# A change to a kernel

A Trainium2 kernel in Tile. Each change is traced through the code before it is run; then its result is given, and at the end why.

## The inputs

From the reference program:

~~~python
D_MODEL = 1024
BATCH = 1
SEQ = 1024
DEPTH = 1
DEC_BATCH = 8
DEC_SEQ = 1
PAST_LEN = 1024
PAGE_SIZE = 128
RW_HEADS = 8
RW_HEAD_DIM = 64
RW_WIDTH = RW_HEADS * RW_HEAD_DIM
DECAY_LORA = 64
AAA_LORA = 64
GATE_LORA = 128
RW_COLS = 3 * RW_WIDTH + DECAY_LORA + AAA_LORA + GATE_LORA
RW_SPLITS = (RW_WIDTH, 2 * RW_WIDTH, 3 * RW_WIDTH, 3 * RW_WIDTH + DECAY_LORA,
             3 * RW_WIDTH + DECAY_LORA + AAA_LORA)
GN_EPS = 64e-5
SWA_HEADS = 8
SWA_KV_HEADS = 2
SWA_GROUPS = SWA_HEADS // SWA_KV_HEADS
SWA_HEAD_DIM = 64
SWA_Q = SWA_HEADS * SWA_HEAD_DIM
SWA_KV = SWA_KV_HEADS * SWA_HEAD_DIM
WINDOW = 128
BLOCK = 128
ROPE_THETA = 500000.0
ROPE_DIM = SWA_HEAD_DIM // 4
MEM_LEN = 256
MEM_HEADS = 4
MEM_HEAD_DIM = 128
MEM_WIDTH = MEM_HEADS * MEM_HEAD_DIM
N_BRANCH = 3
D_FF = 4 * D_MODEL
NORM_EPS = 1e-5
IN_COLS = RW_COLS + SWA_Q + 2 * SWA_KV + MEM_WIDTH + N_BRANCH * D_MODEL
kernel_name = 'hybrid_rwkv7_swa_sink_memxattn_decode_step'
F32 = jnp.float32
~~~

The reference program's inputs, by name, type and shape:

~~~text
x_prompt: float32 [1, 1024, 1024]
x_sample: float32 [8, 1, 1024]
state_rwkv: float32 [1, 8, 8, 64, 64]
state_rwkv_shift: float32 [1, 8, 1792]
cache_swa_k: float32 [1, 8, 128, 2, 64]
cache_swa_v: float32 [1, 8, 128, 2, 64]
cache_mem_k: float32 [1, 8, 256, 4, 128]
cache_mem_v: float32 [1, 8, 256, 4, 128]
mem_prompt: float32 [1, 256, 1024]
norm_mix: float32 [1, 1024]
w_in: float32 [1, 1024, 6144]
rw_mu: float32 [1, 1792]
rw_w0: float32 [1, 512]
rw_w2: float32 [1, 64, 512]
rw_a0: float32 [1, 512]
rw_a2: float32 [1, 64, 512]
rw_g2: float32 [1, 128, 512]
rw_k_k: float32 [1, 512]
rw_k_a: float32 [1, 512]
rw_r_k: float32 [1, 8, 64]
rw_ln_w: float32 [1, 512]
rw_ln_b: float32 [1, 512]
q_norm: float32 [1, 64]
k_norm: float32 [1, 64]
swa_sinks: float32 [1, 8]
mem_norm: float32 [1, 1024]
w_mem_kv: float32 [1, 1024, 1024]
xq_norm: float32 [1, 128]
xk_norm: float32 [1, 128]
w_br_a: float32 [1, 512, 1024]
w_br_b: float32 [1, 512, 1024]
w_br_c: float32 [1, 512, 1024]
w_out: float32 [1, 1024, 1024]
norm_ffn: float32 [1, 1024]
w_up: float32 [1, 1024, 4096]
w_down: float32 [1, 4096, 1024]
~~~

## The kernel

This version passes the check below. Parts that the changes do not touch are left out, as marked.

~~~python
from contextlib import ExitStack
import numpy as np
import concourse.bass as bass
import concourse.tile as tile
from concourse import mybir
from concourse._compat import with_exitstack
F32 = mybir.dt.float32
F32R = mybir.dt.float32r
I32 = mybir.dt.int32
AF = mybir.ActivationFunctionType
ALU = mybir.AluOpType
AX = mybir.AxisListType
PSUM = bass.MemoryType.PSUM
DRAM = bass.MemoryType.DRAM
P = 128
T = 1024
NS = 8
NT = T + NS
D = 1024
KT = D // P
GR = [(0, 384), (384, 384), (768, 264)]
TT = [(i * P, P) for i in range(8)] + [(T, NS)]
# ... lines 23 to 25 left out
CH = 64
NC_ = T // CH
NEG = -1.0e30
HALF_E = 0.3032653298563167
# ... lines 30 to 33 left out
C_MU, C_W0, C_A0, C_KK, C_KA, C_RK, C_LW, C_LB, C_FN, C_QN, C_KN, C_XN, C_N = (
    0, 14, 18, 22, 26, 30, 34, 38, 42, 50, 51, 52, 53)
def consts():
    ident = np.eye(P, dtype=np.float32)
# ... lines 38 to 41 left out
    gmask = np.concatenate([half, half], axis=0)
# ... lines 43 to 47 left out
    hsel = np.zeros((P, 2), np.float32)
    hsel[:64, 0] = 1.0
    hsel[64:, 1] = 1.0
    bd = np.zeros((P, P), np.float32)
# ... lines 52 to 56 left out
    cs, sn = np.cos(ang).astype(np.float32), np.sin(ang).astype(np.float32)
# ... lines 58 to 64 left out
    xinit = np.zeros((P, 8, 32), np.float32)
# ... lines 66 to 78 left out
def tile_step(ctx, tc, I, O):
    nc = tc.nc
    V, A, G, PE, SY = nc.vector, nc.scalar, nc.gpsimd, nc.tensor, nc.sync
    cnt = [0]
    def mark(n):
        if MARK is not None:
            MARK.append((n, nc.get_next_instruction_name()))
    def mk(pool, tag, shape, dt=F32, bufs=1):
        cnt[0] += 1
        return pool.tile(list(shape), dt, name=f"{tag}_{cnt[0]}", tag=tag, bufs=bufs)
    cp = ctx.enter_context(tc.tile_pool(name="cp", bufs=1, reuse_waits="tile"))
    ring = ctx.enter_context(tc.tile_pool(name="ring", bufs=1, reuse_waits="tile"))
# ... lines 91 to 93 left out
    dr = ctx.enter_context(tc.tile_pool(name="dr", bufs=1, space=DRAM))
    def mm_bank(shape=(P, 512)):
        return mk(pm, "mm", shape, bufs=3)
    def sm_bank(shape=(P, 512)):
        return mk(pm, "sm", shape, bufs=3)
    def cp_bank(shape=(P, 512)):
        return mk(pm, "cp", shape, bufs=2)
# ... lines 101 to 105 left out
    def rsqrt(v, y, t):
        V.tensor_scalar(y.bitcast(I32), v.bitcast(I32), 1, None, op0=ALU.logical_shift_right)
        V.tensor_scalar(y.bitcast(I32), y.bitcast(I32), -1.0, MAGIC, op0=ALU.mult, op1=ALU.add)
        for _ in range(3):
            V.tensor_tensor(t, y, y, ALU.mult)
            V.scalar_tensor_tensor(t, t, -0.5, v, ALU.mult, ALU.mult)
            V.scalar_tensor_tensor(y, t, 1.5, y, ALU.add, ALU.mult)
# ... lines 113 to 117 left out
    ident = const("c_ident", [P, P])
# ... lines 119 to 137 left out
    def wpiece(src, a, n, pool=None, tag="w", hbufs=2, eng=V):
        st = mk(ring, "wst", [P, a, n], F32, 2)
# ... lines 140 to 148 left out
    def dense(out, ws, xs, first=True, last=True):
        n = len(ws)
        for k in range(n):
# ... lines 152 to 154 left out
            end = PE.matmul(out, lhsT=wl, rhs=xh, start=False, stop=last and k == n - 1)
# ... lines 156 to 161 left out
    sp = start.enter_context(tc.tile_pool(name="start", bufs=1, reuse_waits="tile"))
    def norm_tile(pool, xt, rows, gain, on_act, put, bufs=3):
# ... lines 164 to 186 left out
    for i, (c0, n) in enumerate(TT):
        xt = mk(sp, "xin", [P, D], F32, 9)
# ... lines 189 to 194 left out
    for i, (c0, n) in enumerate(TT):
# ... lines 196 to 205 left out
    def col(c):
        return pv[:, c:c + 1]
    hsel = const("c_hsel", [P, 2])
    evs = [None, None]
    def slices(c0, evac):
        if not hold and evs[0] is not None:
            hold.append((evs[0],))
        w = wpiece(w_in[:, :, c0:c0 + P], KT, P, eng=G)
        for g, (s, n) in enumerate(GR):
            b = mm_bank([P, n])
            for ks in (range(0, 3), range(3, 6), range(6, KT)):
                dense(b, [(w[0][:, k], w[1][:, k]) for k in ks], [(h[g][0][:, k], h[g][1][:, k]) for k in ks],
                      first=ks[0] == 0, last=ks[-1] == KT - 1)
                if ks[-1] == KT - 1:
                    op = evac(g, s, n, b)
                yield
        evs[:] = evs[1], op
    def flush(gen):
        for _ in gen:
# ... lines 225 to 238 stand in the diff
        for q in range(2):
            b = (sm_bank, cp_bank)[q]([P, 4, P])
            for k in range(4):
                PE.transpose(b[:, k, :n], xt[:n, (4 * q + k) * P:(4 * q + k + 1) * P], ident[:n, :n])
            A.activation(xr[:, 4 * q:4 * q + 4, :n], b[:, :, :n], AF.Copy)
        G.dma_start(xT_d[:, :, c0:c0 + n].rearrange("k p n -> p k n"), xr[:, :, :n])
    start.close()
    gate_d = mk(dr, "gate", [24, P, NT])
    mark('gatedef')
    todo = list(range(24))
    def gate():
        mark('gates')
        i = todo.pop(0)
        def evac(g, s, w, b):
            gt = mk(hp, "gt", [P, w], F32, 2)
            op = A.activation(gt, b, AF.Tanh, scale=0.5)
            G.dma_start(gate_d[i, :, s:s + w], gt)
            return op
        for _ in slices(G0 + i * P, evac):
            yield
            mark('gates')
    def gates(n):
        for _ in range(min(n, len(todo))):
            flush(gate())
    mark('rwinit')
    oa_d = mk(dr, "oa", [4, P, NT])
    zs_d = mk(dr, "zs", [12, P, NT])
    a_d = mk(dr, "amat", [8, 16, 2, 32, 32])
    x_d = mk(dr, "xmat", [8, 16, 2, 32, 32])
    svec_d = mk(dr, "svec", [6, NS, 512])
    ys_d = mk(dr, "ysmp", [NS, 512])
    rw, rwa = ExitStack(), ExitStack()
    ra = rwa.enter_context(tc.tile_pool(name="rwkva", bufs=1, reuse_waits="tile"))
    rk = rw.enter_context(tc.tile_pool(name="rwkvk", bufs=1, side="right", reuse_waits="tile"))
# ... lines 273 to 279 left out
    gmask = mk(rk, "gmask", [P, P])
    SY.dma_start(gmask, I["c_gmask"])
    bd = mk(rk, "bd", [P, P])
    SY.dma_start(bd, I["c_bd"])
    xinit = mk(ra, "xinit", [P, 8, 32])
    SY.dma_start(xinit, I["c_xinit"])
    wa = mk(ra, "wa", [P, 512])
    SY.dma_start(wa[0:64], I["rw_w2"][0])
    SY.dma_start(wa[64:128], I["rw_a2"][0])
    g2 = mk(rk, "g2", [P, 512])
    SY.dma_start(g2, I["rw_g2"][0])
    hw0 = mk(rk, "hw0", [P, 12])
    V.tensor_scalar(hw0[:, 0:8], pv[:, C_W0:C_W0 + 8], 0.5, None, op0=ALU.mult)
    V.tensor_scalar(hw0[:, 8:12], pv[:, C_KA:C_KA + 4], -1.0, 1.0, op0=ALU.mult, op1=ALU.add)
    one64 = mk(rk, "one64", [P, CH])
    V.memset(one64, 1.0)
    bvs = mk(cp, "bvs", [P, 4, NS])
    gs = mk(cp, "gs", [P, 4, NS])
    states = [[mk(rk, f"st{j}{i}", [P, P]) for i in range(2)] for j in range(4)]
    for j in range(4):
        for i in range(2):
            G.memset(states[j][i], 0.0)
    def rw_proj(mt, out):
        z = mk(ra, "z", [P, NT + 1])
# ... lines 304 to 306 left out
        yield from slices(mt * P, evac)
        G.tensor_copy(zl[:, :, mt], z[:, T:T + 9])
        V.tensor_tensor(out[:, 0:T], z[:, 0:T], z[:, 1:T + 1], ALU.subtract)
        V.tensor_tensor(out[:, T:NT], shT[:, :, mt], z[:, T + 1:NT + 1], ALU.subtract)
        V.scalar_tensor_tensor(out, out, col(C_MU + mt), z[:, 1:NT + 1], ALU.mult, ALU.add)
    mark('lora proj')
    wd = mk(ra, "wd", [P, NT])
    flush(rw_proj(12, wd))
    A.activation(wd[0:64], wd[0:64], AF.Tanh)
    sg = mk(rk, "sg", [P, NT])
    flush(rw_proj(13, sg))
    A.activation(sg, sg, AF.Tanh, scale=0.5)
    V.tensor_scalar(sg, sg, 0.5, 0.5, op0=ALU.mult, op1=ALU.add)
# ... lines 320 to 326 stand in the diff
            SY.dma_start(zs_d[mt], zs)
    flush(pair_proj(0))
    mark('mem')
    mem_ = ExitStack()
    sp = mem_.enter_context(tc.tile_pool(name="mem", bufs=1, side="right", reuse_waits="tile"))
    def put_mem(t):
        def put(b, q):
            o = (slice(None), slice(4 * q, 4 * q + 4), slice(t * P, t * P + P))
            A.activation(hm[0][o], b, AF.Copy)
            V.tensor_tensor(hm[1][o], b, hm[0][o].bitcast(F32), ALU.subtract)
        return put
    gmem = mk(sp, "gmem", [P, D])
    SY.dma_start(gmem, I["mem_norm"][0].partition_broadcast(P))
    hm = (mk(sp, "hmh", [P, KT, 256], F32R), mk(sp, "hml", [P, KT, 256], F32R))
    for t in range(2):
        xt = mk(sp, "xin", [P, D], F32, 2)
        SY.dma_start(xt, I["mem_prompt"][0, t * P:(t + 1) * P, :])
        norm_tile(sp, xt, P, gmem, t == 0, put_mem(t), 2)
# ... lines 345 to 349 left out
    for hf in range(2):
        bb = [mm_bank(), mm_bank()]
        for kp in range(4):
            w = wpiece(wkv[:, 2 * kp:2 * kp + 2, hf * 512:hf * 512 + 512], 2, 512)
            for mt in range(2):
                ms = slice(mt * P, mt * P + P)
                dense(bb[mt], [(hm[0][:, 2 * kp + k, ms], hm[1][:, 2 * kp + k, ms]) for k in range(2)],
                      [(w[0][:, k], w[1][:, k]) for k in range(2)], first=kp == 0, last=kp == 3)
        for mt in range(2):
            if hf == 0:
                sq = mk(sp, "msq", [P, 4, P])
                A.activation(sq, bb[mt].rearrange("p (a b) -> p a b", a=4), AF.Square)
                ss = mk(sp, "mss", [P, 3, 4])
                V.tensor_reduce(ss[:, 0], sq, AX.X, ALU.add)
                V.tensor_scalar(ss[:, 0], ss[:, 0], 1.0 / P, 1e-5, op0=ALU.mult, op1=ALU.add)
                rsqrt(ss[:, 0], ss[:, 1], ss[:, 2])
                mkn = mk(sp, "mkn", [P, 4, P], F32, 2)
                V.tensor_tensor(mkn, bb[mt].rearrange("p (a b) -> p a b", a=4),
                                ss[:, 1].unsqueeze(2).to_broadcast([P, 4, P]), ALU.mult)
                V.tensor_tensor(mkn, mkn, xkg.unsqueeze(1).to_broadcast([P, 4, P]), ALU.mult)
                G.dma_start(O[6][0, 0, mt * P:(mt + 1) * P], mkn)
                G.dma_start(mk_d[mt], mkn)
            else:
                mvt = mk(sp, "mvt", [P, 512], F32, 2)
                A.activation(mvt, bb[mt], AF.Copy)
# ... lines 375 to 608 stand in the diff
    xs_d = mk(dr, "xsd", [NS, 512])
    ms_ = ExitStack()
    xa = ms_.enter_context(tc.tile_pool(name="xatta", bufs=1, reuse_waits="tile"))
    xs, xsqs = mk(xa, "xs", [P, NS, 4]), mk(xa, "xsqs", [P, NS, 4])
    def xhead(hd):
        mark(f'X{hd}')
        xg = mk(xa, "xg", [P, NT])
        xsq = mk(xa, "xsq", [P, NT])
        xh, xl = mk(xa, "xh", [P, NT], F32R, 4), mk(xa, "xl", [P, NT], F32R, 4)
        def evac(g, s, n, b):
            A.activation(xsq[:, s:s + n], b, AF.Square)
            return A.activation(xg[:, s:s + n], b, AF.Copy, scale=col(C_XN))
        in_proj(X0 + hd * P, evac)
        A.activation(xh, xg, AF.Copy)
        V.tensor_tensor(xl, xg, xh.bitcast(F32), ALU.subtract)
        G.tensor_copy(xs[:, :, hd], xg[:, T:NT])
        G.tensor_copy(xsqs[:, :, hd], xsq[:, T:NT])
        sb = sm_bank([P, 8])
        for i in range(8):
            PE.matmul(sb[:, i:i + 1], lhsT=xsq[:, i * P:(i + 1) * P], rhs=ones, start=True, stop=True)
        sn = mk(xa, "xsn", [P, 4, 8], F32, 4)
        V.tensor_scalar(sn[:, 0], sb, 1.0 / P, 1e-5, op0=ALU.mult, op1=ALU.add)
        rsqrt(sn[:, 0], sn[:, 1], sn[:, 2])
        V.tensor_scalar(sn[:, 1], sn[:, 1], P ** -0.5, None, op0=ALU.mult)
# ... lines 633 to 643 stand in the diff
    zlt = mk(rp, "zlt", [9 * NRT, P])
    V.tensor_copy(zlt, b)
    G.dma_start(O[3].rearrange("a b (t p) -> (a b t) p", p=P), zlt[0:NRT])
    G.dma_start(O[9].rearrange("a b (t p) -> (a b t) p", p=P), zlt[NRT:])
    rw.close()
    smp_ = ExitStack()
    xm = smp_.enter_context(tc.tile_pool(name="xsmp", bufs=1, side="right", reuse_waits="tile"))
    xp = ms_.enter_context(tc.tile_pool(name="xattb", bufs=1, side="right", reuse_waits="tile"))
    def xunit(hd, u, xh, xl, sn):
        mark(f'XA{hd}')
        b = cp_bank([P, 2, 256])
        for a in range(2):
            ts = slice((2 * u + a) * P, (2 * u + a + 1) * P)
            pins[0] = dense(b[:, a], [(xh[:, ts], xl[:, ts])], [(mkT[0][:, hd], mkT[1][:, hd])])
        mx = mk(xp, "mx", [P, 4, 2], F32, 6)
        pins[1] = V.tensor_reduce(mx[:, 0], b, AX.X, ALU.max)
        V.tensor_tensor(mx[:, 1], mx[:, 0], sn[:, 3, 2 * u:2 * u + 2], ALU.mult)
        e = mk(xp, "e", [P, 2, 256], F32, 5)
        for a in range(2):
            A.activation(e[:, a], b[:, a], AF.Exp, bias=mx[:, 1, a:a + 1], scale=sn[:, 1, 2 * u + a:2 * u + a + 1],
# ... lines 664 to 670 left out
        for mt in range(2):
# ... lines 672 to 685 left out
    def skewed(units, lag=(0, 1, 2)):
# ... lines 687 to 700 left out
    for mt in range(2):
# ... lines 702 to 713 left out
    def rwkv_sample():
# ... lines 715 to 751 left out
        Y = mk(xm, "kc", [NS, 512], F32, 5)
        SY.dma_start(Y, ys_d)
        st = mk(xm, "gst", [NS, 8, 6])
        ag = mk(xm, "gag", [NS, 8, 2])
# ... lines 756 to 758 left out
        vv = mk(xm, "gvv", [NS, 3, 8])
        V.tensor_scalar(vv[:, 0], ag[:, :, 1], 64e-5, None, op0=ALU.add)
        rsqrt(vv[:, 0], vv[:, 1], vv[:, 2])
        for i in range(8):
            ys = Y[:, i * 64:i * 64 + 64]
# ... lines 764 to 781 left out
    def xsample():
# ... lines 783 to 788 left out
        sb = sm_bank([32, 1])
        PE.matmul(sb, lhsT=xsqs.rearrange("p b h -> p (b h)"), rhs=ones, start=True, stop=True)
        sv = mk(xm, "xssv", [32, 8])
# ... lines 792 to 814 left out
        for mt in range(2):
# ... lines 816 to 820 left out
        A.activation(es, b, AF.Exp, bias=sv[:, 4:5], scale=sv[:, 1:2], accum_out=sv[:, 5:6])
# ... lines 822 to 826 left out
        for mt in range(2):
# ... lines 828 to 846 left out
    def both():
        r, x = rwkv_sample(), xsample()
        for _ in r:
# ... lines 850 to 853 left out
        for _ in x:
# ... lines 855 to 867 left out
    bp = sw.enter_context(tc.tile_pool(name="swab", bufs=1, side="right", reuse_waits="tile"))
# ... lines 869 to 883 left out
        for hh in (0, 64):
# ... lines 885 to 889 left out
    def head_norm(sq, ntile, post):
        sb = sm_bank([P, 9, 2])
        for i, (c0, n) in enumerate(TT[:ntile]):
            PE.matmul(sb[:n, i], lhsT=sq[:, c0:c0 + n], rhs=hsel, start=True, stop=True)
        sn = mk(bp, "sn", [P, 3, 9, 2], F32, 2)
# ... lines 895 to 906 left out
    sn = head_norm(ksq, 9, 1.0)
    for q in range(3):
        tl = TT[4 * q:4 * q + 4]
        c0, n = tl[0][0], sum(w for _, w in tl)
# ... lines 911 to 952 left out
    for i, nm in enumerate(("cache_swa_k", "cache_swa_v")):
# ... lines 954 to 957 left out
    def qtile(j):
# ... lines 959 to 965 left out
        sn = head_norm(qsq, 8, 0.125)
# ... lines 967 to 1025 left out
    def qunits():
        tiles = [qtile(0)]
        for j in range(4):
            if j < 3:
                tiles.append(qtile(j + 1))
            else:
                flush(smp)
                swe.close()
                ep.append(early.enter_context(tc.tile_pool(name="branch", bufs=1, reuse_waits="tile")))
# ... lines 1035 to 1098 left out
        A.activation(s, s, AF.Exp, bias=rw_[:, 5:6], accum_out=rw_[:, 6:7])
# ... lines 1100 to 1139 left out
    def split_out(pool, d, x=""):
        oh, ol = [mk(pool, f"o{c}{x}", [P, 4, NT], F32R) for c in "hl"]
        for j in range(4):
            mark('split')
            st = mk(ring, "wst", [P, NT], F32, 2)
# ... lines 1145 to 1163 left out
    for i, (d, nm, gi) in enumerate(((oc_d, "w_br_c", 16), (oa_d, "w_br_a", 0), (ob_d, "w_br_b", 8))):
# ... lines 1165 to 1190 left out
    def sbuf(name, side=None):
        st = ctx.enter_context(ExitStack())
        return st, st.enter_context(tc.tile_pool(name=name, bufs=1, side=side, reuse_waits="tile"))
    pz = ctx.enter_context(tc.tile_pool(name="pz", bufs=1, space=PSUM))
    cb = [sbuf("cb0")[1], None]
    pp = sbuf("pp")[1]
# ... lines 1197 to 1200 left out
    def parts(t):
# ... lines 1202 to 1246 left out
    def second_norm(p):
# ... lines 1248 to 1252 left out
        sn = mk(wo1, "sn", [N3, 3, 6], F32, 2)
# ... lines 1254 to 1287 left out
    for _ in out_pass(0):
# ... lines 1289 to 1294 left out
    for _ in norm:
# ... lines 1296 to 1310 left out
    def stream(units, load, block, keys, done, slots, lead=None, after=None):
# ... lines 1312 to 1341 left out
        def fill():
            while at[0] < len(seq) and seq[at[0]][0] in raw and free:
                u, i = seq[at[0]]
                at[0] += 1
                if i == 5:
                    add(u, 5, (1, 0), (1, 1), ALU.add)
                    add(u, 6, ws[u, 5], (0, 0), ALU.subtract)
                    add(u, 3, (0, 1), ws[u, 6], ALU.subtract)
                elif i == 7:
                    add(u, 7, (0, 0), (1, 0), ALU.subtract)
                x = {1: (0, 0), 2: (0, 1), 4: (1, 1)}.get(i)
                x = ws[u, i] if x is None else x
                sl = free.pop(0)
                t = mk(sl[0], sl[1], [P, 2, len(keys(u)), P], F32R, sl[2])
                for (hi, v), (lo, _) in zip(segs(t[:, 0], u, x), segs(t[:, 1], u, x)):
                    A.activation(hi, v, AF.Copy)
                    low(lo, v, hi)
                left[u, i] = t, sl
                if i == 4 and u + 2 < units:
                    raw[u + 2] = load(u + 2)
# ... lines 1362 to 1398 left out
    wsx, tf = [], []
# ... lines 1400 to 1496 left out
    def after(u, i):
        if u < 2 and i == 3:
            load_x1(2)
        c, j = u // 4, u % 4
        if c + 1 < len(SZ):
            ahead = [r for r in pairs[c + 1] if r - 4 < pairs[c][0]]
            late = [r for r in pairs[c + 1] if r not in ahead]
            if j < len(ahead) and i == 1:
                fq.append(feeding(ahead[j]))
            while fq and next(fq[0], None) is None:
                fq.pop(0)
            if j == 2 and i == 1:
                for r in late:
                    feed(r)
            if j == 3:
                for r in late:
                    f = feeds[r]
                    feed_put(r)(i, f[i])
                    if i == 2:
                        G.tensor_tensor(f[4], f[2], f[6], ALU.subtract)
        if c == len(SZ) - 1 and i in (3, 4):
            m = 2 * j + (i == 4)
            z = bank(2)
            zz = z.rearrange("p l (t n) -> p (l t) n", n=P)
            for t in range(8):
                PE.transpose(zz[:, t], x1[m][:, t * P:(t + 1) * P], ident)
            yt = mk(ring, "wst", [P, 8, P], F32, 2)
            A.activation(yt, zz, AF.Copy)
            SY.dma_start(O[0][0, :, m * P:(m + 1) * P].rearrange("(t p) d -> p t d", p=P), yt)
            if m % 4 == 3:
                z = bank(2)
                for q in range(4):
                    PE.transpose(z[:NS, 0, q * P:(q + 1) * P], x1[m - 3 + q][:, T:NT], ident)
                yt = ubt((NS, 512))
                A.activation(yt, z[:NS, 0], AF.Copy)
                SY.dma_start(O[1].rearrange("b s d -> (b s) d")[:, (m - 3) * P:(m + 1) * P], yt)
# ... lines 1533 to 1535 left out
        for _ in feeding(r):
# ... lines 1537 to 1546 left out
def kernel(**inputs):
# ... lines 1548 to 1550 left out
    arrays, ins, outs = {}, {}, []
# ... lines 1552 to 1554 left out
        ins[name] = nc.dram_tensor(f"in_{name}", a.shape, mybir.dt.from_np(a.dtype), kind="ExternalInput").ap()
    for i, shape in enumerate(_OUTS):
        outs.append(nc.dram_tensor(f"out_{i}", shape, F32, kind="ExternalOutput").ap())
# ... lines 1558 to 1561 left out
~~~

## The check

Each version is built for the chip and then run in the instruction-level simulator with its race detector on. The run must end, and the outputs must be finite and agree with the reference within bounds. A version can fail by a data race, a semaphore race, a deadlock, NaN or inf, wrong values, a read of memory that it has not written, or a refusal by the build. The simulator fills memory that was never written with NaN and refuses most reads of bytes that still belong to an earlier tile. Tile gives a tile its slot at its first write; tiles of one tag take their slots in the order in which the code first writes them, while other ready work may be reordered; a deadlock over slots is found when the kernel is built.

## Change 1, to the kernel above

~~~diff
--- before.py
+++ after.py
@@ -225,14 +225,6 @@
             pass
     def in_proj(c0, evac):
         flush(slices(c0, evac))
-    filler = []
-    def fill(op, n=1):
-        with tc.issue_after(op.ins):
-            while n and filler:
-                if next(filler[0], filler) is filler:
-                    filler.pop(0)
-                else:
-                    n -= 1
     mark('xT')
     for (c0, n), xt in zip(TT, xts):
         xr = mk(sp, "xr", [P, KT, P], F32, 9)
@@ -320,7 +312,7 @@
     def pair_proj(j):
         mark(f'P{j}')
         for mt in (4 + j, j, 8 + j):
-            zs = mk(ra, "zso", [P, NT], F32, 2)
+            zs = mk(ra, "zso", [P, NT])
             for _ in rw_proj(mt, zs):
                 yield
                 mark(f'P{j}')
@@ -375,234 +367,329 @@
                 G.dma_start(O[7][0, 0, mt * P:(mt + 1) * P].rearrange("m a d -> m (a d)"), mvt)
                 G.dma_start(mv_d[mt], mvt)
     mem_.close()
+    flush(pair_proj(1))
     rp = rw.enter_context(tc.tile_pool(name="rwkvb", bufs=1, side="right", reuse_waits="tile"))
-    HN = NC_ // 2
-    W = T // 2
-    def unit(j, hf):
-        u = 2 * j + hf
-        t0 = W * hf
-        n = W + NS * hf
-        js = slice(j * P, (j + 1) * P)
-        parts = [(0, 256), (256, 264)] if hf else [(0, 512)]
-        mark(f'F{j}{hf}')
-        zr, zk, zv = [mk(ra, nm, [P, W + NS], F32, 2) for nm in ("zr", "zk", "zv")]
-        for t, mt in ((zk, 4 + j), (zr, j), (zv, 8 + j)):
-            SY.dma_start(t[:, :n], zs_d[mt, :, t0:t0 + n])
-        lw, aa = mk(ra, "lw", [P, W + NS]), mk(ra, "aa", [P, W + NS])
-        for s, w in parts:
-            ts = slice(t0 + s, t0 + s + w)
-            b = sm_bank([P, w])
-            PE.matmul(b, lhsT=wa[0:64, js], rhs=wd[0:64, ts], start=True, stop=True)
-            A.activation(lw[:, s:s + w], b, AF.Tanh, bias=hw0[:, j:j + 1], scale=0.5)
-            b = sm_bank([P, w])
-            PE.matmul(b, lhsT=wa[64:128, js], rhs=wd[64:128, ts], start=True, stop=True)
-            A.activation(aa[:, s:s + w], b, AF.Tanh, bias=hw0[:, 4 + j:5 + j], scale=0.5)
-        V.tensor_scalar(lw[:, :n], lw[:, :n], -HALF_E, -HALF_E, op0=ALU.mult, op1=ALU.add)
-        V.tensor_scalar(aa[:, :n], aa[:, :n], 0.5, 0.5, op0=ALU.mult, op1=ALU.add)
-        if hf:
-            sv = mk(ra, "sv", [P, 6, NS])
-            A.activation(sv[:, 1], lw[:, W:n], AF.Exp)
-        for c in range(HN):
-            cs = slice(c * CH, c * CH + CH)
-            V.tensor_tensor_scan(lw[:, cs], one64, lw[:, cs], 0.0, ALU.mult, ALU.add)
-        kk, tmp = mk(ra, "kk", [P, W + NS]), mk(ra, "tmp", [P, HN, CH + 1])
-        tf = tmp.rearrange("p c t -> p (c t)")
-        A.activation(tf[:, :n], zk[:, :n], AF.Square, scale=col(C_KK + j))
-        tl = [(i * P, P) for i in range(4)] + ([(W, NS)] if hf else [])
-        nt = len(tl)
-        sb = sm_bank([P, 5, 2])
-        for i, (c0, w) in enumerate(tl):
-            PE.matmul(sb[:w, i], lhsT=tf[:, c0:c0 + w], rhs=hsel, start=True, stop=True)
-        sn = mk(ra, "sn", [P, 3, 5, 2])
-        V.tensor_scalar(sn[:, 0, 0:4], sb[:, 0:4], 1e-24, None, op0=ALU.max)
-        if hf:
-            G.memset(sn[:, 0, 4], 1.0)
-            V.tensor_scalar(sn[0:NS, 0, 4], sb[0:NS, 4], 1e-24, None, op0=ALU.max)
-        rsqrt(sn[:, 0, :nt], sn[:, 1, :nt], sn[:, 2, :nt])
-        for q in range(0, nt, 4):
-            tq = tl[q:q + 4]
-            c0, w4 = tq[0][0], sum(w for _, w in tq)
-            b = sm_bank([P, 512])
-            for i, (s, w) in enumerate(tq):
+    W, Q4, HN = T // 2, T // 4, NC_ // 2
+    WS = W + 2 * NS
+    def unit(jj, q):
+        u = 4 * jj + q
+        t0 = Q4 * q
+        end = q == 3
+        n = WS if end else W
+        tag = f'{jj}{q}'
+        pr = slice(2 * jj, 2 * jj + 2)
+        js = [slice((2 * jj + e) * P, (2 * jj + e + 1) * P) for e in range(2)]
+        spans = [[slice(e * Q4, e * Q4 + Q4)] + ([slice(W + e * NS, W + e * NS + NS)] if end else []) for e in range(2)]
+        banks = [(0, W, [(e, slice(e * Q4, e * Q4 + Q4), slice(t0, t0 + Q4)) for e in range(2)])]
+        if end:
+            banks.append((W, 2 * NS, [(e, slice(e * NS, e * NS + NS), slice(T, NT)) for e in range(2)]))
+        zr = zk = zv = lw = aa = sv = kk = tmp = tl = nt = bv = gc = BR = CK = GM = gm = CKT = UV = X = Y = None
+        def forms():
+            nonlocal zr, zk, zv, lw, aa, sv, kk, tmp, tl, nt, bv, gc, BR, CK
+            mark('F' + tag)
+            zr, zk, zv = [mk(ra, nm, [P, WS], F32, 2) for nm in ("zr", "zk", "zv")]
+            for t, mt in ((zk, 4), (zr, 0), (zv, 8)):
+                z = zs_d[mt + 2 * jj:mt + 2 * jj + 2].rearrange("j p n -> p j n")
+                SY.dma_start(t[:, 0:W].rearrange("p (j n) -> p j n", j=2), z[:, :, t0:t0 + Q4])
+                if end:
+                    SY.dma_start(t[:, W:n].rearrange("p (j n) -> p j n", j=2), z[:, :, T:NT])
+            lw, aa = mk(ra, "lw", [P, WS]), mk(ra, "aa", [P, WS])
+            for s, w, cols in banks:
+                for t, hs, h0 in ((lw, slice(0, 64), 0), (aa, slice(64, 128), 4)):
+                    b = sm_bank([P, w])
+                    for e, c, ts in cols:
+                        PE.matmul(b[:, c], lhsT=wa[hs, js[e]], rhs=wd[hs, ts], start=True, stop=True)
+                    for e, c, ts in cols:
+                        i = h0 + 2 * jj + e
+                        A.activation(t[:, s + c.start:s + c.stop], b[:, c], AF.Tanh, bias=hw0[:, i:i + 1], scale=0.5)
+            yield
+            mark('F' + tag)
+            V.tensor_scalar(lw[:, :n], lw[:, :n], -HALF_E, -HALF_E, op0=ALU.mult, op1=ALU.add)
+            V.tensor_scalar(aa[:, :n], aa[:, :n], 0.5, 0.5, op0=ALU.mult, op1=ALU.add)
+            if end:
+                sv = mk(ra, "sv", [P, 2, 6, NS])
+                A.activation(sv[:, :, 1], lw[:, W:n].rearrange("p (j n) -> p j n", j=2), AF.Exp)
+            yield
+            mark('F' + tag)
+            for c in range(HN):
+                cs = slice(c * CH, c * CH + CH)
+                V.tensor_tensor_scan(lw[:, cs], one64, lw[:, cs], 0.0, ALU.mult, ALU.add)
+            kk, tmp = mk(ra, "kk", [P, WS]), mk(ra, "tmp", [P, WS])
+            for e in range(2):
+                for c in spans[e]:
+                    A.activation(tmp[:, c], zk[:, c], AF.Square, scale=col(C_KK + 2 * jj + e))
+            yield
+            mark('F' + tag)
+            tl = [(i * P, P) for i in range(4)] + ([(W, 2 * NS)] if end else [])
+            nt = len(tl)
+            sb = sm_bank([P, 5, 2])
+            for i, (c0, w) in enumerate(tl):
+                PE.matmul(sb[:w, i], lhsT=tmp[:, c0:c0 + w], rhs=hsel, start=True, stop=True)
+            yield
+            mark('F' + tag)
+            sn = mk(ra, "sn", [P, 3, 5, 2])
+            V.tensor_scalar(sn[:, 0, 0:4], sb[:, 0:4], 1e-24, None, op0=ALU.max)
+            if end:
+                G.memset(sn[:, 0, 4], 1.0)
+                V.tensor_scalar(sn[0:2 * NS, 0, 4], sb[0:2 * NS, 4], 1e-24, None, op0=ALU.max)
+            rsqrt(sn[:, 0, :nt], sn[:, 1, :nt], sn[:, 2, :nt])
+            yield
+            mark('F' + tag)
+            bb = []
+            for s, w, cols in banks:
+                b = sm_bank([P, w])
+                for i, (c0, cw) in enumerate(tl):
+                    if s <= c0 < s + w:
+                        for hh in range(2):
+                            PE.matmul(b[hh * 64:hh * 64 + 64, c0 - s:c0 - s + cw],
+                                      lhsT=sn[:cw, 1, i, hh:hh + 1].to_broadcast([cw, 64]), rhs=ident[:cw, :cw],
+                                      start=True, stop=True)
+                bb.append(b)
+            yield
+            mark('F' + tag)
+            for (s, w, cols), b in zip(banks, bb):
+                for e, c, ts in cols:
+                    o = slice(s + c.start, s + c.stop)
+                    V.scalar_tensor_tensor(kk[:, o], zk[:, o], col(C_KK + 2 * jj + e), b[:, c], ALU.mult, ALU.mult)
+            yield
+            mark('F' + tag)
+            for e in range(2):
+                i = 2 * jj + e
+                for c in spans[e]:
+                    V.tensor_scalar(tmp[:, c], aa[:, c], col(C_KA + i), hw0[:, 8 + i:9 + i], op0=ALU.mult, op1=ALU.add)
+            V.tensor_tensor(zk[:, :n], zk[:, :n], tmp[:, :n], ALU.mult)
+            for e in range(2):
+                for c in spans[e]:
+                    V.scalar_tensor_tensor(tmp[:, c], zr[:, c], col(C_RK + 2 * jj + e), zk[:, c], ALU.mult, ALU.mult)
+            yield
+            mark('F' + tag)
+            bv = mk(rp, "bv", [P, WS], F32, 3)
+            for s, w, cols in banks:
+                b = sm_bank([P, w])
+                PE.matmul(b, lhsT=bd, rhs=tmp[:, s:s + w], start=True, stop=True)
+                V.tensor_tensor(bv[:, s:s + w], b, zv[:, s:s + w], ALU.mult)
+            V.tensor_tensor(aa[:, :n], aa[:, :n], kk[:, :n], ALU.mult)
+            if end:
+                G.tensor_copy(bvs[:, pr], bv[:, W:n].rearrange("p (j n) -> p j n", j=2))
+                for i, t in ((0, zr), (2, zk), (3, zv), (4, kk), (5, aa)):
+                    G.tensor_copy(sv[:, :, i], t[:, W:n].rearrange("p (j n) -> p j n", j=2))
+                b = sm_bank([12 * NS, P])
+                PE.transpose(b, sv.rearrange("p e a b -> p (e a b)"), ident)
+                svt = mk(ra, "svt", [12 * NS, P])
+                A.activation(svt, b, AF.Copy)
+                for e in range(2):
+                    SY.dma_start(svec_d.rearrange("a b n -> (a b) n")[:, js[e]], svt[e * 6 * NS:(e + 1) * 6 * NS])
+            def ch(t):
+                return t[:, 0:W].rearrange("p (c t) -> p c t", t=CH)
+            gc = mk(rp, "gc", [P, HN], F32, 2)
+            ex = tmp[:, 0:HN * (CH + 1)].rearrange("p (c t) -> p c t", c=HN)
+            G.memset(ex[:, :, 0:1], 1.0)
+            A.activation(ex[:, :, 1:CH + 1], ch(lw), AF.Exp)
+            A.activation(lw[:, 0:W], lw[:, 0:W], AF.Exp, scale=-1.0)
+            G.tensor_copy(gc, ex[:, :, CH])
+            yield
+            mark('F' + tag)
+            BR, CK = mk(rp, "BR", [P, HN, 2, CH], F32, 2), mk(ra, "CK", [P, HN, 2, CH])
+            V.scalar_tensor_tensor(BR[:, :, 0], ch(kk), -1.0, ex[:, :, 0:CH], ALU.mult, ALU.mult)
+            V.tensor_tensor(CK[:, :, 0], ch(aa), ch(lw), ALU.mult)
+            V.tensor_tensor(BR[:, :, 1], ch(zr), ex[:, :, 1:CH + 1], ALU.mult)
+            V.tensor_tensor(CK[:, :, 1], ch(zk), ch(lw), ALU.mult)
+        def within():
+            nonlocal GM, gm, CKT, UV, X
+            mark('G' + tag)
+            GM = mk(rp, "GM", [P, HN, 2, P], F32, 2)
+            for c4 in range(2):
+                if c4:
+                    yield
+                    mark('G' + tag)
+                bb = [sm_bank([P, 4, P]), sm_bank([P, 4, P])]
+                for i in range(4):
+                    for hh in range(2):
+                        hs = slice(hh * 64, hh * 64 + 64)
+                        PE.matmul(bb[hh][:, i], lhsT=CK[hs, 4 * c4 + i].rearrange("p a t -> p (a t)"),
+                                  rhs=BR[hs, 4 * c4 + i].rearrange("p a t -> p (a t)"), start=True, stop=True)
                 for hh in range(2):
-                    PE.matmul(b[hh * 64:hh * 64 + 64, s - c0:s - c0 + w],
-                              lhsT=sn[:w, 1, q + i, hh:hh + 1].to_broadcast([w, 64]), rhs=ident[:w, :w],
-                              start=True, stop=True)
-            V.scalar_tensor_tensor(kk[:, c0:c0 + w4], zk[:, c0:c0 + w4], col(C_KK + j), b[:, :w4], ALU.mult, ALU.mult)
-        V.tensor_scalar(tf[:, :n], aa[:, :n], col(C_KA + j), hw0[:, 8 + j:9 + j], op0=ALU.mult, op1=ALU.add)
-        V.tensor_tensor(zk[:, :n], zk[:, :n], tf[:, :n], ALU.mult)
-        V.tensor_tensor(tf[:, :n], zr[:, :n], zk[:, :n], ALU.mult)
-        bdr = mk(ra, "bdr", [P, P])
-        V.tensor_scalar(bdr, bd, col(C_RK + j), None, op0=ALU.mult)
-        bv = mk(rp, "bv", [P, W + NS], F32, 2)
-        for s, w in parts:
-            b = sm_bank([P, w])
-            PE.matmul(b, lhsT=bdr, rhs=tf[:, s:s + w], start=True, stop=True)
-            V.tensor_tensor(bv[:, s:s + w], b, zv[:, s:s + w], ALU.mult)
-        V.tensor_tensor(aa[:, :n], aa[:, :n], kk[:, :n], ALU.mult)
-        if hf:
-            G.tensor_copy(bvs[:, j], bv[:, W:n])
-            for i, t in ((0, zr), (2, zk), (3, zv), (4, kk), (5, aa)):
-                G.tensor_copy(sv[:, i], t[:, W:n])
-            b = sm_bank([6 * NS, P])
-            PE.transpose(b, sv.rearrange("p a b -> p (a b)"), ident)
-            svt = mk(ra, "svt", [6 * NS, P])
-            A.activation(svt, b, AF.Copy)
-            SY.dma_start(svec_d.rearrange("a b n -> (a b) n")[:, js], svt)
-        def ch(t):
-            return t[:, 0:W].rearrange("p (c t) -> p c t", t=CH)
-        gc = mk(rp, "gc", [P, HN], F32, 2)
-        G.memset(tmp[:, :, 0:1], 1.0)
-        A.activation(tmp[:, :, 1:CH + 1], ch(lw), AF.Exp)
-        A.activation(lw[:, 0:W], lw[:, 0:W], AF.Exp, scale=-1.0)
-        G.tensor_copy(gc, tmp[:, :, CH])
-        BR, CK = mk(rp, "BR", [P, HN, 2, CH], F32, 2), mk(ra, "CK", [P, HN, 2, CH])
-        V.scalar_tensor_tensor(BR[:, :, 0], ch(kk), -1.0, tmp[:, :, 0:CH], ALU.mult, ALU.mult)
-        V.tensor_tensor(CK[:, :, 0], ch(aa), ch(lw), ALU.mult)
-        V.tensor_tensor(BR[:, :, 1], ch(zr), tmp[:, :, 1:CH + 1], ALU.mult)
-        V.tensor_tensor(CK[:, :, 1], ch(zk), ch(lw), ALU.mult)
-        mark(f'G{j}{hf}')
-        GM = mk(rp, "GM", [P, HN, 2, P], F32, 2)
-        for c4 in range(2):
-            bb = [sm_bank([P, 4, P]), sm_bank([P, 4, P])]
+                    V.tensor_tensor(GM[:, 4 * c4:4 * c4 + 4, hh], bb[hh], gmask.unsqueeze(1).to_broadcast([P, 4, P]), ALU.mult)
+            gm = GM.rearrange("p c h t -> p (c h) t")
+            for k in range(2):
+                ks = slice(32 * k, 32 * k + 32)
+                SY.dma_start(a_d[u, :, k].rearrange("m s t -> s m t"), gm[ks, :, ks])
+            yield
+            mark('G' + tag)
+            for x in range(2):
+                xs_ = slice(4 * x, 4 * x + 4)
+                G.tensor_tensor(CK[:, xs_].rearrange("p c a t -> p c (a t)"), CK[:, xs_].rearrange("p c a t -> p c (a t)"),
+                                gc[:, xs_].unsqueeze(2).to_broadcast([P, 4, P]), ALU.mult)
+            CKT, UV = mk(rp, "CKT", [P, HN, P], F32, 2), mk(rp, "UV", [P, HN, P], F32, 2)
+            for x in range(2):
+                b = sm_bank([P, 4, P])
+                for i in range(4):
+                    PE.transpose(b[:, i], CK[:, 4 * x + i].rearrange("p a t -> p (a t)"), ident)
+                A.activation(CKT[:, 4 * x:4 * x + 4], b, AF.Copy)
+            b = sm_bank([P, 4, P])
             for i in range(4):
+                PE.transpose(b[:, i], zv[:, i * P:(i + 1) * P], ident)
+            for par in range(2):
+                A.activation(UV[64:128].rearrange("p (c e) v -> p c e v", e=2)[:, :, par], b[par * 64:par * 64 + 64], AF.Copy)
+            yield
+            mark('I' + tag)
+            AT = mk(ra, "AT", [P, 32, 32])
+            for x in range(4):
+                SY.dma_start(AT[32 * x:32 * x + 32], a_d[u].rearrange("m k s t -> (m k) s t"))
+            X = mk(rp, "X", [P, 8, 32])
+            V.tensor_copy(X, xinit)
+            for s in range(31):
+                if s in (7, 14, 21):
+                    yield
+                    mark('I' + tag)
+                r, w = s // 4 + 1, 31 - s
+                xt = mk(ra, "xt", [P, 80])
+                o = xt[:, :r * w].rearrange("p (a b) -> p a b", b=w)
+                V.tensor_tensor(o, X[:, 0:r, s:s + 1].to_broadcast([P, r, w]), AT[:, s:s + 1, s + 1:].to_broadcast([P, r, w]),
+                                ALU.mult)
+                V.tensor_tensor(X[:, 0:r, s + 1:], X[:, 0:r, s + 1:], o, ALU.add)
+            xv = x_d[u].rearrange("m k (c q) t -> q (m k) c t", q=4)
+            for x in range(4):
+                SY.dma_start(xv[x], X[32 * x:32 * x + 32])
+            for k in range(2):
+                ks = slice(32 * k, 32 * k + 32)
+                SY.dma_start(gm[ks, :, ks], x_d[u, :, k].rearrange("m c t -> c m t"))
+            yield
+            mark('Io' + tag)
+            XW = mk(rp, "XW", [64, 16, 32])
+            V.transpose(XW[0:32], gm[0:32, :, 0:32])
+            b = sm_bank([64, 16, 32])
+            for m in range(16):
+                PE.matmul(b[32:64, m], lhsT=gm[0:32, m, 32:64], rhs=XW[0:32, m], start=True, stop=True)
+            A.activation(XW[32:64], b[32:64], AF.Copy)
+            yield
+            mark('Io' + tag)
+            b = sm_bank([32, 16, 32])
+            for m in range(16):
+                PE.matmul(b[:, m], lhsT=XW[32:64, m], rhs=gm[32:64, m, 32:64], start=True, stop=True)
+            A.activation(gm[0:32, :, 32:64], b, AF.Copy)
+        def chain():
+            nonlocal Y
+            mark('C' + tag)
+            Y = mk(rp, "Y", [P, 4, P], F32, 2)
+            UVc = UV.rearrange("p (e c) v -> p e c v", e=2)
+            Yc = Y.rearrange("p (e i) v -> p e i v", e=2)
+            both = [(e, hh, slice(hh * 64, hh * 64 + 64)) for e in range(2) for hh in range(2)]
+            for cc in range(4):
+                ST = [states[2 * jj + e] for e in range(2)]
+                S, S2 = [t[cc % 2] for t in ST], [t[(cc + 1) % 2] for t in ST]
+                cs = [cc, 4 + cc]
+                pp = cp_bank([P, 2, P])
+                for e, hh, hs in both:
+                    PE.matmul(pp[:, e, hs], lhsT=GM[64:128, cs[e], hh], rhs=UV[64:128, cs[e], hs], start=e + hh == 0,
+                              stop=True, skip_group_check=e + hh > 0)
+                for e in range(2):
+                    PE.matmul(pp[:, e], lhsT=BR[:, cs[e]].rearrange("p a t -> p (a t)"), rhs=S[e], start=False, stop=True,
+                              skip_group_check=True)
+                pt = mk(rp, "pt", [64, 2, P], F32, 2)
+                A.activation(pt, pp[0:64], AF.Copy)
+                yield
+                mark('C' + tag)
+                pz = cp_bank([P, 512])
+                pu, ps = pz[0:64, 0:2 * P].rearrange("p (e v) -> p e v", e=2), pz[:, 2 * P:3 * P].rearrange("p (e v) -> p e v", e=2)
+                for e, hh, hs in both:
+                    PE.matmul(pu[:, e, hs], lhsT=GM[0:64, cs[e], hh, 0:64], rhs=pt[:, e, hs], start=True, stop=True)
+                A.activation(UVc[0:64, :, cc], pu, AF.Copy)
+                yield
+                mark('C' + tag)
+                for e, hh, hs in both:
+                    PE.matmul(ps[hs, e], lhsT=CKT[:, cs[e], hs], rhs=UV[:, cs[e], hs], start=True, stop=True)
+                for e, hh, hs in both:
+                    PE.matmul(pp[64:128, e, hs], lhsT=GM[0:64, cs[e], hh, 64:128], rhs=UV[0:64, cs[e], hs], start=False, stop=True,
+                              skip_group_check=True)
+                A.activation(Yc[(cc % 2) * 64:(cc % 2) * 64 + 64, :, cc // 2], pp[64:128], AF.Copy)
+                yield
+                mark('C' + tag)
+                for e, hh, hs in both:
+                    V.scalar_tensor_tensor(S2[e][hs, hs], S[e][hs, hs], gc[hs, cs[e]:cs[e] + 1], ps[hs, e], ALU.mult, ALU.add)
+                if cc < 3:
+                    yield
+                    mark('C' + tag)
+        def after():
+            mark('N' + tag)
+            if end:
+                b = sm_bank([P, 2, P])
+                for e in range(2):
+                    PE.transpose(b[:, e], states[2 * jj + e][0], ident)
+                so = mk(rp, "so", [P, 2, 64])
                 for hh in range(2):
                     hs = slice(hh * 64, hh * 64 + 64)
-                    PE.matmul(bb[hh][:, i], lhsT=CK[hs, 4 * c4 + i].rearrange("p a t -> p (a t)"),
-                              rhs=BR[hs, 4 * c4 + i].rearrange("p a t -> p (a t)"), start=True, stop=True)
-            for hh in range(2):
-                V.tensor_tensor(GM[:, 4 * c4:4 * c4 + 4, hh], bb[hh], gmask.unsqueeze(1).to_broadcast([P, 4, P]), ALU.mult)
-        gm = GM.rearrange("p c h t -> p (c h) t")
-        for k in range(2):
-            ks = slice(32 * k, 32 * k + 32)
-            SY.dma_start(a_d[u, :, k].rearrange("m s t -> s m t"), gm[ks, :, ks])
-        CKT, UV = mk(rp, "CKT", [P, HN, P], F32, 2), mk(rp, "UV", [P, HN, P], F32, 2)
-        for q in range(2):
+                    A.activation(so[hs], b[hs, :, hs], AF.Copy)
+                for e in range(2):
+                    i = 4 * jj + 2 * e
+                    SY.dma_start(O[2][0, 0, i:i + 2].rearrange("h v k -> (h v) k"), so[:, e])
+            st = mk(rp, "gst", [P, 8, 6])
+            ag = mk(rp, "gag", [P, 8, 2])
+            for i in range(8):
+                V.bn_stats(st[:, i], Y[:, i // 2, (i % 2) * 64:(i % 2) * 64 + 64])
+                V.bn_aggr(ag[:, i], st[:, i])
+            yield
+            mark('N' + tag)
+            vv = mk(rp, "gvv", [P, 3, 8])
+            V.tensor_scalar(vv[:, 0], ag[:, :, 1], 64e-5, None, op0=ALU.add)
+            rsqrt(vv[:, 0], vv[:, 1], vv[:, 2])
+            for i in range(8):
+                ys = Y[:, i // 2, (i % 2) * 64:(i % 2) * 64 + 64]
+                V.tensor_scalar(ys, ys, ag[:, i, 0:1], vv[:, 1, i:i + 1], op0=ALU.subtract, op1=ALU.mult)
+            yield
+            mark('N' + tag)
             b = sm_bank([P, 4, P])
             for i in range(4):
-                PE.transpose(b[:, i], CK[:, 4 * q + i].rearrange("p a t -> p (a t)"), ident)
-            A.activation(CKT[:, 4 * q:4 * q + 4], b, AF.Copy)
-        b = sm_bank([P, 4, P])
-        for i in range(4):
-            PE.transpose(b[:, i], zv[:, i * P:(i + 1) * P], ident)
-        for par in range(2):
-            A.activation(UV[64:128].rearrange("p (c e) v -> p c e v", e=2)[:, :, par], b[par * 64:par * 64 + 64], AF.Copy)
-        mark(f'I{j}{hf}')
-        AT = mk(ra, "AT", [P, 32, 32])
-        for q in range(4):
-            SY.dma_start(AT[32 * q:32 * q + 32], a_d[u].rearrange("m k s t -> (m k) s t"))
-        X = mk(rp, "X", [P, 8, 32])
-        V.tensor_copy(X, xinit)
-        for s in range(31):
-            r, w = s // 4 + 1, 31 - s
-            xt = mk(ra, "xt", [P, 80])
-            o = xt[:, :r * w].rearrange("p (a b) -> p a b", b=w)
-            V.tensor_tensor(o, X[:, 0:r, s:s + 1].to_broadcast([P, r, w]), AT[:, s:s + 1, s + 1:].to_broadcast([P, r, w]),
-                            ALU.mult)
-            V.tensor_tensor(X[:, 0:r, s + 1:], X[:, 0:r, s + 1:], o, ALU.add)
-        yield
-        mark(f'Io{j}{hf}')
-        xv = x_d[u].rearrange("m k (c q) t -> q (m k) c t", q=4)
-        for q in range(4):
-            SY.dma_start(xv[q], X[32 * q:32 * q + 32])
-        for k in range(2):
-            ks = slice(32 * k, 32 * k + 32)
-            SY.dma_start(gm[ks, :, ks], x_d[u, :, k].rearrange("m c t -> c m t"))
-        XW = mk(rp, "XW", [64, 16, 32])
-        V.transpose(XW[0:32], gm[0:32, :, 0:32])
-        b = cp_bank([64, 16, 32])
-        for m in range(16):
-            PE.matmul(b[32:64, m], lhsT=gm[0:32, m, 32:64], rhs=XW[0:32, m], start=True, stop=True)
-        A.activation(XW[32:64], b[32:64], AF.Copy)
-        b = cp_bank([32, 16, 32])
-        for m in range(16):
-            PE.matmul(b[:, m], lhsT=XW[32:64, m], rhs=gm[32:64, m, 32:64], start=True, stop=True)
-        A.activation(gm[0:32, :, 32:64], b, AF.Copy)
-        mark(f'C{j}{hf}')
-        Y = mk(rp, "Y", [P, 4, P])
-        for c in range(HN):
-            S, S2 = states[j][c % 2], states[j][(c + 1) % 2]
-            pp = cp_bank([P, P])
-            PE.matmul(pp, lhsT=BR[:, c].rearrange("p a t -> p (a t)"), rhs=S, start=True, stop=False)
-            for hh in range(2):
-                hs = slice(hh * 64, hh * 64 + 64)
-                pp1 = PE.matmul(pp[0:64, hs], lhsT=GM[64:128, c, hh, 0:64], rhs=UV[64:128, c, hs], start=False, stop=hh == 1)
-            sgm = mk(rp, "sgm", [P, P], F32, 2)
-            G.tensor_scalar(sgm, S, gc[:, c:c + 1], None, op0=ALU.mult)
-            yield pp1
-            mark(f'C{j}{hf}')
-            pt = mk(rp, "pt", [64, P], F32, 2)
-            A.activation(pt, pp[0:64], AF.Copy)
-            pz = cp_bank([P, 2, P])
-            pu, ps = pz[0:64, 0], pz[:, 1]
-            for hh in range(2):
-                hs = slice(hh * 64, hh * 64 + 64)
-                pu1 = PE.matmul(pu[:, hs], lhsT=GM[0:64, c, hh, 0:64], rhs=pt[:, hs], start=True, stop=True)
-            yield pu1
-            mark(f'C{j}{hf}')
-            A.activation(UV[0:64, c], pu, AF.Copy)
-            PE.matmul(ps, lhsT=CKT[:, c], rhs=UV[:, c], start=True, stop=True)
-            for hh in range(2):
-                hs = slice(hh * 64, hh * 64 + 64)
-                V.scalar_tensor_tensor(S2[hs, hs], ps[hs, hs], gc[hs, c:c + 1], sgm[hs, hs], ALU.mult, ALU.add)
-            for hh in range(2):
-                hs = slice(hh * 64, hh * 64 + 64)
-                py1 = PE.matmul(pp[64:128, hs], lhsT=GM[:, c, hh, 64:128], rhs=UV[:, c, hs], start=False, stop=hh == 1)
-            yield py1
-            mark(f'C{j}{hf}')
-            A.activation(Y[(c % 2) * 64:(c % 2) * 64 + 64, c // 2], pp[64:128], AF.Copy)
-        mark(f'N{j}{hf}')
-        if hf:
-            b = cp_bank([P, P])
-            PE.transpose(b, states[j][0], ident)
-            so = mk(rp, "so", [P, 64])
-            for hh in range(2):
-                hs = slice(hh * 64, hh * 64 + 64)
-                A.activation(so[hs], b[hs, hs], AF.Copy)
-            SY.dma_start(O[2][0, 0, 2 * j:2 * j + 2].rearrange("h v k -> (h v) k"), so)
-        st = mk(rp, "gst", [P, 8, 6])
-        ag = mk(rp, "gag", [P, 8, 2])
-        for i in range(8):
-            V.bn_stats(st[:, i], Y[:, i // 2, (i % 2) * 64:(i % 2) * 64 + 64])
-            V.bn_aggr(ag[:, i], st[:, i])
-        vv = mk(rp, "gvv", [P, 3, 8])
-        V.tensor_scalar(vv[:, 0], ag[:, :, 1], 64e-5, None, op0=ALU.add)
-        rsqrt(vv[:, 0], vv[:, 1], vv[:, 2])
-        for i in range(8):
-            ys = Y[:, i // 2, (i % 2) * 64:(i % 2) * 64 + 64]
-            V.tensor_scalar(ys, ys, ag[:, i, 0:1], vv[:, 1, i:i + 1], op0=ALU.subtract, op1=ALU.mult)
-        b = cp_bank([P, 4, P])
-        for i in range(4):
-            PE.transpose(b[:, i], Y[:, i], ident)
-        V.scalar_tensor_tensor(bv[:, 0:W], b.rearrange("p a t -> p (a t)"), col(C_LW + j), bv[:, 0:W], ALU.mult, ALU.add)
-        for s, w in parts:
-            b = cp_bank([P, w])
-            PE.matmul(b, lhsT=g2[:, js], rhs=sg[:, t0 + s:t0 + s + w], start=True, stop=True)
-            m = min(w, W - s)
-            V.scalar_tensor_tensor(bv[:, s:s + m], bv[:, s:s + m], col(C_LB + j), b[:, :m], ALU.add, ALU.mult)
-            if m < w:
-                V.tensor_copy(gs[:, j], b[:, m:w])
-        SY.dma_start(oa_d[j, :, t0:t0 + W], bv[:, 0:W])
-    def run(chain):
-        for op in chain:
-            if op is not None:
-                fill(op, NS_)
-    NG, NS_ = 3, 1
-    prev = None
-    for hf in range(2):
-        for j in range(4):
-            g = unit(j, hf)
-            next(g)
-            if hf == 0 and j < 3:
-                filler.append(pair_proj(j + 1))
-            else:
-                filler.extend(gate() for _ in range(NG))
-            if prev is not None:
-                run(prev)
-            for f in filler:
-                flush(f)
-            filler.clear()
-            prev = g
+                PE.transpose(b[:, i], Y[:, i], ident)
+            b = b.rearrange("p a t -> p (a t)")
+            for e in range(2):
+                c = spans[e][0]
+                V.scalar_tensor_tensor(bv[:, c], b[:, c], col(C_LW + 2 * jj + e), bv[:, c], ALU.mult, ALU.add)
+            yield
+            mark('N' + tag)
+            for s, w, cols in banks:
+                b = sm_bank([P, w])
+                for e, c, ts in cols:
+                    PE.matmul(b[:, c], lhsT=g2[:, js[e]], rhs=sg[:, ts], start=True, stop=True)
+                if s == 0:
+                    for e, c, ts in cols:
+                        V.scalar_tensor_tensor(bv[:, c], bv[:, c], col(C_LB + 2 * jj + e), b[:, c], ALU.add, ALU.mult)
+                else:
+                    V.tensor_copy(gs[:, pr], b.rearrange("p (j n) -> p j n", j=2))
+            SY.dma_start(oa_d[pr, :, t0:t0 + Q4].rearrange("j p n -> p j n"), bv[:, 0:W].rearrange("p (j n) -> p j n", j=2))
+        return forms(), within(), chain(), after()
+    ENG = {mybir.EngineType.PE, mybir.EngineType.DVE}
+    FILL = (2, 1, 1, 1, 1, 1, 1, 1, 1, 1)
+    units = [unit(jj, q) for jj in range(2) for q in range(4)]
+    def step(u, k, n=1):
+        if 0 <= u < 8:
+            for _ in range(n):
+                next(units[u][k], None)
+    SLOTS = ["gF", "Gf", "G*f", "Gf", "N", "*G", "Gf", "Gf", "*Gf", "Nf", "Nf", "*NGf"]
+    def beat(u, fill):
+        for i, slot in enumerate(SLOTS):
+            step(u, 2)
+            for x in slot:
+                if x == "*":
+                    step(u, 2)
+                else:
+                    step(*{"g": (u, 1), "F": (u + 1, 0), "G": (u + 1, 1), "f": (u + 2, 0), "N": (u - 1, 3)}[x])
+            for _ in range(fill):
+                while next(work, None) == "end":
+                    pass
+    def jobs():
+        for j in (2, 3):
+            yield from pair_proj(j)
+        while todo:
+            yield from gate()
+            yield "end"
+    work = jobs()
+    with tc.manual_schedule(engines=ENG):
+        for u in range(-2, 8):
+            beat(u, FILL[u + 2])
+    while next(work) != "end":
+        pass
+    prev = units[7][3]
     rwa.close()
     mark('xatt')
     oc_d = mk(dr, "oc", [4, P, NT])
@@ -633,11 +720,9 @@
         V.tensor_scalar(sn[:, 3], sn[:, 1], -1.0, None, op0=ALU.mult)
         return xh, xl, sn
     heads = [xhead(hd) for hd in range(4)]
-    filler.extend(gate() for _ in range(2))
-    run(prev)
-    for f in filler:
-        flush(f)
-    filler.clear()
+    mark('gates')
+    gates(2)
+    flush(prev)
     mark('zl')
     b = sm_bank([9 * NRT, P])
     PE.transpose(b, zl.rearrange("p a b -> p (a b)"), ident)
~~~

### Trace

1. The diff in order.
- `filler`/`fill` go, with their `tc.issue_after` edges.
- `zso` (pool `ra`) goes from 2 slots to 1.
- `flush(pair_proj(1))` is added before `rp` opens.
- `unit(j, hf)` (one head pair, 512 tokens) becomes `unit(jj, q)` (two pairs, 256 tokens), split into generators `forms`, `within`, `chain`, `after`. Tiles in `ra`/`rp`, PSUM tags `sm` (3) and `cp` (2), DRAM `zs_d`, `a_d`, `x_d`, `svec_d`, `oa_d`.
- `SLOTS`, `beat` and `jobs` run under `tc.manual_schedule` for PE and DVE.
- The tail uses `gates(2)` and `flush(prev)`.

2. `zso` with one slot. The next `rw_proj` writes `out` only after `slices` ends, and `SY.dma_start(zs_d[mt], zs)` of the previous trip is already emitted. The write waits for that DMA and nothing waits the other way, so the cost is only time.

3. Do the generator lengths match the slots?
- `forms`: 9 yields, 10 segments. `f` occurs in slots 1, 2, 3, 6, 7, 8, 9, 10, 11 (9 times), then `F` in the next beat's slot 0. Total 10.
- `within`: yields after c4=0, after `a_d`, after `UV`, at s=7, 14, 21, after the `gm` loads and after the first `XW` product. That makes 9 segments. `G` occurs in slots 1, 2, 3, 5, 6, 7, 8, 11 (8 times), plus `g`.
- `chain`: 4·4−1 = 15 yields, 16 segments; 12 slot steps plus four `*`.
- `after`: 4 segments; `N` in slots 4, 9, 10, 11.

All four agree. Unit 7's `after` is left for `flush(prev)`.

4. In slot 0, `step(u, 2)` precedes `g`, the last segment of `within(u)`. Does chain segment 1 read something `g` has yet to write? `g` ends with `A.activation(gm[0:32, :, 32:64], b, AF.Copy)`. Segment 1 reads `GM[64:128, ...]`, `UV[64:128, ...]`, `BR` and the states. The first read of `GM[0:64]` is in segment 2, in slot 1, after `g`. Closed.

5. Is `zs_d` written before it is read? Units 0 to 3 need pairs 0 and 1, both flushed earlier. Unit 4 needs pairs 2 and 3 and first reads at beat u=2, slot 1. Each `rw_proj` yields 9 times, so two pairs yield 54 and call 55 emits the last store. Calls before beat 2: 24+12+12+12 = 60. The slices `zs_d[mt+2*jj : +2]` with mt 4, 0, 8 name the rows stored as `4+j, j, 8+j`. Closed.

6. Gates. The fill makes 24 + 9·12 = 132 calls that do not return "end"; 132−54 = 78, which is 8 gates and 6 steps. The final `while next(work) != "end"` completes the ninth, then `gates(2)` makes 11. The old code emitted 3+12+2 = 17 by then. The remaining 13 depend on calls to `gates` in left-out lines; `min(n, len(todo))` caps them, and nothing printed shows a shortage.

7. The `pp` accumulation. First trip, cc=0: the e=0, hh=0 matmul has `start=True`, M=128, so all four quadrants of the bank are cleared. The Trainium skill (PSUM) says a later matmul without the flag overwrites where the bit is clear and adds where it is set. The other three cover columns 64:128, 128:192, 192:256 and overwrite; the two `BR` matmuls then add over all 256. `pp[64:128]` receives the third group with bits still set. Does any start in between clear them? The next starts go to `pz`, a different `cp` bank. Columns per group are disjoint. Row order in `pp` is rows 64–127, then full height, then rows 0–63, and the matmuls on rows 0–63 come only after TensorE has waited for `pt`, which is copied from `pp` after the first two groups. Closed.

8. Is the algebra the same? Old: `S2 = ps*gc + S*gc` with unscaled `CK`. New: `CK` is multiplied by `gc` on Pool after both `GM` halves have read it, then transposed into `CKT`; `S2 = S*gc + ps`. `gc` is per key partition and chunk, matching `CK[:, c]`. The old Y matmul had K=128; its lower half is now in the first M=128 matmul. `ps[hs, e]` holds exactly the diagonal blocks used before. The chunk index is `4e+cc`, and `UVc` and `Yc` split the same way. Four trips alternate states 0→1→0→1→0, so each unit starts and ends in `[0]`, the one `after` transposes.

9. Is `ex` within `tmp`? 8·65 = 520 of 528 columns, all written by the memset and the Exp. The earlier readers of `tmp` (hsel, `bd` matmuls) are tracked as WAR. For `end`, `sv` is [P,2,6,8]: row 1 by Exp, rows 0, 2, 3, 4, 5 by Pool, so 96 columns are full; `svt` rows 0:48 and 48:96 match the [48,128] targets. `sn[:, 0, 4]` is set to 1.0 before 0:16 is overwritten, so `rsqrt` reads no unwritten lanes. The bank (512, 16) picks `tl[4]` only.

10. Can fixed PE/DVE order exhaust `sm` or `cp`? `sb` is held from slot 6 to slot 7; the `G` segment between is number 6, steps of the `X` loop only. `bb` (two banks at q=3) is held from slot 8 to slot 9; between come `chain` (`cp`), fill (`mm`) and `N` segment 2 (no PSUM). In slot 1, `within` takes two banks and consumes them in the same segment. At most 3 are live. `cp`: `pp` spans segments 1–3, `pz` 2–4, so two are live and the next `pp` follows the last Y copy. Closed.

11. SBUF slots. `bv` has 3: `bv(u+2)` is written in slot 11's `f`, after `N` has finished `bv(u-1)` in that slot. `gc` has 2: `gc(u+2)` is written in the same `f`, after `*` ran chain segment 16, the last reader of `gc(u)`. `BR(u+1)`, `GM`, `CKT`, `UV` replace those of u−1. `CK(u+1)` and `lw(u+2)` come after their predecessors' last reads (`within` segment 3; `F`). `Y` has 2, with `Y(u-1)` still in `after`. Every reuse waits only on earlier program order, so no cycle forms.

12. Closing `ra` before `flush(prev)`: `after` touches `Y`, `bv`, `sg`, `g2`, states and `rp` tiles, none in `ra`. Closed.

13. Legality and space. `S2` has one SBUF tensor and one PSUM tensor input on the same partitions; the Pool scale reads only SBUF; matmul widths are ≤512. Growth: `rp` bv +2176, Y +2048, pt +1024, so +256, sgm −1024 = +4480; `ra` zso −4128, bdr −512, others +512 = −4128. Net is +352 bytes; the absolute total is left out. After `ra` closes, `xa` (about 42 KB) stands where `ra` (about 47 KB) was, so the larger `rp` makes no new peak there.

14. Weighing. The riskiest new access is the split accumulation in `pp`, closed by `start=e + hh == 0` with `pz` in its own bank. Next is slot reuse under fixed order, closed by `"*NGf"` placing `*` and `N` before `f`. The open points are the left-out gate calls and the 352 bytes. A pass is forecast.

Verdict before the run: it passes the check (chance of passing: 77 in 100).

### Result

The version passed the check.

## Why change 1 passed

A near version produced NaN or inf:

~~~text
NonfiniteError: gate_96_539 has 33792 nan elements, 25.581395348837212%
~~~

From that version to this one:

~~~diff
--- before.py
+++ after.py
@@ -676,5 +676,6 @@
                     step(*{"g": (u, 1), "F": (u + 1, 0), "G": (u + 1, 1), "f": (u + 2, 0), "N": (u - 1, 3)}[x])
             for _ in range(fill):
-                next(work, None)
+                while next(work, None) == "end":
+                    pass
     def jobs():
         for j in (2, 3):
@@ -682,8 +683,11 @@
         while todo:
             yield from gate()
+            yield "end"
     work = jobs()
     with tc.manual_schedule(engines=ENG):
         for u in range(-2, 8):
             beat(u, FILL[u + 2])
+    while next(work) != "end":
+        pass
     prev = units[7][3]
     rwa.close()
~~~

The easiest place to break was the gate work that the beats leave unfinished. `gate()` takes its index with `todo.pop(0)` at its first step, so no later `gates(n)` call returns to an abandoned one. The fill makes 12·(2+9) = 132 counted calls. The two pairs use 54, and the remaining 78 are eight gates of 9 yields and 6 yields of a ninth. Six yields finish groups (0, 384) and (384, 384) of `GR`; group (768, 264) is not evacuated, so its `G.dma_start` into `gate_d` is never emitted.

The near version drops `work` there. Its message matches: 128·264 = 33792 elements are NaN, and 264/1032 = 25.58 % of a [128, 1032] slab. The code gives this rule, and the check's text gives the other half: memory never written holds NaN.

The passing version adds `yield "end"` after each gate and `while next(work) != "end"` after the beats, which runs the ninth gate to its end. The inner `while next(work, None) == "end"` keeps markers from using up fill calls. The ninth gate is still suspended when the drain starts and its last yield is the "end" marker, so the drain cannot run out; fifteen indices remain in `todo` then, and thirteen after `gates(2)`.

On a chip. No chip run of this version is shown, and a pass in the simulator leaves that open.

The trace in hindsight. The forecast was right. Step 6 decided it: both versions make its 78 calls, "8 gates and 6 steps", and the closing `while` that completes the ninth is exactly what the near version lacked. Step 14 ranked `pp` accumulation and slot reuse as riskiest and left out the drain that step 6 had already closed; the near run shows the drain was the sharper edge. Steps 6 and 13 rested on left-out lines, for the later `gates` calls and for the absolute space total. The pass settles both for this build: the remaining 13 gates get written and the net 352 bytes fit.

To carry over. When a generator claims its work item at its first step and a fixed number of calls drives it, count calls against yields and check that whatever is suspended when the calls stop is drained before its output is read.
